# A change to a kernel

A Trainium2 kernel in Tile for eight cores. Each change is traced through the code before it is run; then its result is given, and at the end why.

## The inputs

From the reference program:

~~~python
D_MODEL = 1024
BATCH = 1
SEQ = 1024
DEPTH = 1
N_BRANCH = 4
BW = 256
EPS = 1e-6
RWKV_HEADS = 4
RWKV_HEAD = BW // RWKV_HEADS
RWKV_DECAY_LORA = 64
RWKV_A_LORA = 64
RWKV_SHIFT_WIDTH = 3 * BW + RWKV_DECAY_LORA + RWKV_A_LORA
RWKV_LN_EPS = 64e-5
HGRN_HEADS = 4
HGRN_EXPAND = BW // HGRN_HEADS
HGRN_VHEAD = BW // HGRN_HEADS
HGRN_CHUNK = 64
RET_HEADS = 4
RET_VHEAD = BW // RET_HEADS
RET_QKHEAD = RET_VHEAD // 2
RET_QK = RET_HEADS * RET_QKHEAD
RET_CHUNK = 128
ROPE_BASE = 10000.0
LRU_BLOCKS = 4
LRU_BLOCK = BW // LRU_BLOCKS
CONV_WIDTH = 4
LRU_C = 8.0
IN_SPLITS = (
    BW, BW, BW, RWKV_DECAY_LORA, RWKV_A_LORA, BW,
    BW, BW, BW, BW,
    RET_QK, RET_QK, BW, BW,
    BW, BW,
    N_BRANCH * D_MODEL,
)
IN_WIDTH = sum(IN_SPLITS)
kernel_name = "hybrid_rwkv7_hgrn2_retnet_rglru_trunk"
~~~

## The kernel

This version passes the check below. Parts that the changes do not touch are left out, as marked.

~~~python
import ml_dtypes
import numpy as np
import concourse.bass as bass
from concourse import mybir
BF = mybir.dt.bfloat16
F32 = mybir.dt.float32
U16 = mybir.dt.uint16
AF = mybir.ActivationFunctionType
OP = mybir.AluOpType
ds = bass.ds
HALO = 4
W = 128 + HALO
# ... lines 13 to 21 left out
        self.parts, self.at, self.n = [], {}, 0
    def add(self, name, arr):
        arr = np.asarray(arr, dtype=np.float64).reshape(128, -1)
        self.at[name] = (self.n, self.n + arr.shape[1])
        self.parts.append(arr)
        self.n += arr.shape[1]
    def array(self):
        return np.concatenate(self.parts, axis=1)
def _tables():
# ... lines 31 to 47 left out
    cb.add("id64", row % 64 == np.arange(64)[None, :])
    rot = np.zeros((128, 128))
    for o in range(128):
        d = o % 32
        if d < 16:
            rot[o + 16, o] = -1.0
        else:
            rot[o - 16, o] = 1.0
# ... lines 56 to 62 stand in the diff
    h = np.arange(4, dtype=np.float32)
    lg = np.log1p(-np.exp2(-5.0 - h)).astype(np.float64)
    lgp = lg[i // 32]
    inv = (1.0 / (10000.0 ** np.linspace(0.0, 1.0, 16, dtype=np.float32))).astype(np.float32)
    pc = np.zeros((8, 128, 4 * 128 + 2))
    for c in range(8):
        pos = (np.arange(128) + 128 * c).astype(np.float32)
        ang = (inv[(i % 32) % 16][:, None] * pos[None, :]).astype(np.float64)
# ... lines 71 to 79 left out
def kernel(tc, ins, outs):
    nc = tc.nc
    V, A, G, T = nc.vector, nc.scalar, nc.gpsimd, nc.tensor
    out = outs[0]
    cb, cu, pc, gC = _tables()
    id_d = nc.inline_tensor(np.eye(128).astype(ml_dtypes.bfloat16), name="idtab")
    cb_d = nc.inline_tensor(cb.array().astype(ml_dtypes.bfloat16), name="cbtab")
    cu_d = nc.inline_tensor(cu.array().astype(np.uint16), name="cutab")
    pc_d = nc.inline_tensor(pc.astype(ml_dtypes.bfloat16), name="pctab")
    gc_d = nc.inline_tensor(gC, name="gctab")
    from contextlib import ExitStack
    with ExitStack() as es:
        sb = es.enter_context(tc.sbuf_pool(name="sb", bufs=1))
        wk = es.enter_context(tc.sbuf_pool(name="wk", bufs=1))
        ps = es.enter_context(tc.psum_pool(name="ps", bufs=1))
        def S(shape, dt, name, tag=None):
            return sb.tile(shape, dt, name=name, tag=tag or name)
        def P2(name):
            return ps.tile([128, 512], F32, name=name, tag="mm", bufs=2)
        def PG(name):
            return ps.tile([128, 512], F32, name=name, tag="g", bufs=4)
        pid_sp = nc.sync.partition_id()
        pid_v = nc.vector.partition_id()
# ... lines 103 to 110 left out
        ident = identt[:]
# ... lines 112 to 115 left out
        win = ins["w_in"][0].rearrange("(k p) n -> p k n", p=128)
# ... lines 117 to 121 left out
        def load_ws(q):
            w = S([128, 8, 128], BF, "ws%d" % q)
            ws.append(w)
            return nc.sync.dma_start(w[:], win[:, :, ds(nc.sync.snap(offs[q] * 128), 128)])
        load_ws(0)
        PR = S([37, 128], BF, "PR")
        at = {}
        r = 0
        for key, n in (("rwkv_mu", 7), ("rwkv_w0", 2), ("rwkv_a0", 2), ("rwkv_kk", 2), ("rwkv_ka", 2), ("rwkv_rk", 2),
                       ("lru_lam", 2), ("lru_conv_w", 8), ("lru_conv_b", 2), ("lru_ba", 2), ("lru_bx", 2),
                       ("hgrn_norm_g", 2), ("ret_norm_g", 2)):
            src = ins[key][0]
            src = src.flatten().rearrange("(r c) -> r c", c=128)
            nc.sync.dma_start(PR[r:r + n, :], src)
            at[key] = r
            r += n
        lora = S([128, 256], BF, "lora")
# ... lines 139 to 145 stand in the diff
        xg = S([128, 2, 8, 4, 128], BF, "xg", tag="gH")
        modr = S([128, 8, 3], F32, "modr")
        dst = [S([128, 8, W], BF, "dst%d" % s) for s in range(3)]
        mgd = S([128, 8, 512], BF, "mgd")
        SRx = S([128, 8, 128], F32, "SRx")
        SR = SRx[:].bitcast(BF)
        SHx = S([128, 8, 102], F32, "SHx")
        SH = SHx[:].bitcast(BF)
        dram = es.enter_context(tc.tile_pool(name="dr", bufs=1, space=bass.MemoryType.DRAM))
        fin = dram.tile([8, 128, 1024], BF, name="fin")
        cc = es.enter_context(tc.collective(
            replica_groups=[list(range(8))],
            shared_outs=[xg[:], modr[:], dst[0][:], dst[1][:], dst[2][:], mgd[:], SRx[:], SHx[:], fin[:]], sems=10))
        def gather(i, o, src):
            inc = cc.remote_dma_broadcast_einops(o[:], src[:], remote_sem=cc.sems[i], repeat="R p f -> S p R f")
            cc.wait_inc(cc.sems[i], 16, acquire=[o[:]])
        def a2a(i, o, src):
            cc.remote_dma_broadcast_einops(o[:], src[:], remote_sem=cc.sems[i], rearrange="R p S f -> S p R f")
            cc.wait_inc(cc.sems[i], 16, acquire=[o[:]])
# ... lines 165 to 167 left out
        def zero_ps(t, n):
            T.matmul(t[:, 0:n], lhsT=zeros[:], rhs=CB[:, 0:n], start=True, stop=True, skip_group_check=True)
        def mm(o, l, r_, start=True, stop=True):
            T.matmul(o, lhsT=l, rhs=r_, start=start, stop=stop, skip_group_check=True)
        ALL = {mybir.EngineType.PE, mybir.EngineType.DVE, mybir.EngineType.Activation, mybir.EngineType.Pool}
        front = tc.manual_schedule(engines=ALL)
# ... lines 174 to 197 left out
        sends = []
        def share(i, o, src):
            cc.remote_dma_broadcast_einops(o, src, remote_sem=cc.sems[i], repeat="R p k t -> S p R k t")
            sends.append(cc.last_trigger)
        tps = [PG("xtp") for _ in range(2)]
        for hf in range(2):
# ... lines 204 to 206 left out
        for hf in range(2):
# ... lines 208 to 210 left out
        for i in range(3):
            for k in range(8):
                T.matmul(modp[:, i:i + 1], lhsT=wmod[:, k, 128 * i:128 * i + 128], rhs=sc[:, k:k + 1], start=(k == 0), stop=False, skip_group_check=True)
            T.matmul(modp[:, i:i + 1], lhsT=bm[0:1, 128 * i:128 * i + 128], rhs=one1[:], start=False, stop=True, skip_group_check=True)
        V.tensor_copy(mods[:], modp[:, 0:3])
        share(7, xg[:, 0], xl[:, 0])
        cc.remote_dma_broadcast_einops(modr[:], mods[:], remote_sem=cc.sems[0], repeat="R p f -> S p R f")
        share(8, xg[:, 1], xl[:, 1])
        last_send = sends[-1].ins
        cc.wait_inc(cc.sems[0], 16, acquire=[modr[:]])
        cc.wait_inc(cc.sems[7], 16, acquire=[xg[:, 0]])
# ... lines 222 to 256 stand in the diff
        G.memset(Sst[:, 0], 0.0)
        Sbd = S([128, 2, 128], BF, "Sbd")
        G.memset(Sbd[:], 0.0)
        Hbd = S([128, 2, 128], BF, "Hbd")
        G.memset(Hbd[:], 0.0)
        Rbd = S([128, 4, 64], BF, "Rbd")
        G.memset(Rbd[:], 0.0)
        LH = S([128, 2, 9], F32, "LH")
        G.memset(LH[:], 0.0)
        usrc = [S([128, 8, W], BF, "usrc%d" % s) for s in range(3)]
        for s in range(3):
            G.memset(usrc[s][:, 0, 0:HALO], 0.0)
        zf = S([128, 128], F32, "zf")
        G.memset(zf[:], 0.0)
# ... lines 271 to 301 stand in the diff
        def hn(k):
            return xg[:, k // 4, :, k % 4, :]
        def modulate(k):
            if k % 4 == 2:
                A.activation(hn(k), hn(k), AF.Identity, bias=md[:, k:k + 1], scale=gk[:, k:k + 1])
            else:
                V.tensor_scalar(hn(k), hn(k), gk[:, k:k + 1], md[:, k:k + 1], OP.mult, OP.add)
        halves = [[(P2 if q == 0 else PG)("u%d" % q) for _ in range(2)] for q in range(3)]
        def project(q, ks):
            for k in ks:
                for hf in range(2):
                    T.matmul(halves[q][hf][:].rearrange("p (r t) -> p r t", r=4), lhsT=ws[q][:, k, :], rhs=hn(k)[:, 4 * hf:4 * hf + 4, :], start=(k == 0), stop=(k == 7), skip_group_check=True)
        def features(q):
            u = usrc[q]
            for hf in range(2):
                o = u[:, 4 * hf:4 * hf + 4, HALO:W]
                i_ = halves[q][hf][:].rearrange("p (q t) -> p q t", q=4)
                if hf == 0:
                    A.copy(o, i_)
                else:
# ... lines 322 to 327 stand in the diff
        project(1, range(0, 2))
# ... lines 329 to 368 stand in the diff
        for p in range(2):
            V.tensor_tensor_scan(bt[:, p, 1:129], ones1[:, 0:128], lwt[:, 128 * p:128 * p + 128], 0.0, OP.mult, OP.add)
        E3 = S([128, 2, 129], F32, "E3")
# ... lines 372 to 623 stand in the diff
        bnp = PG("bnp")
        for p in range(2):
            mm(bnp[:, 2 * p:2 * p + 2], rk[:, p, :], cbs("ind2"))
        bon = wk.tile([128, 4, 64], F32, name="bon", tag="tf", bufs=8)
        V.tensor_tensor(bon[:], VT[:].rearrange("p (h d) -> p h d", h=4), bnp[:, 0:4].unsqueeze(2).to_broadcast([128, 4, 64]), OP.mult)
        bnf = S([128, 256], BF, "bnf")
        V.tensor_tensor(bnf[:], bon[:].rearrange("p h d -> p (h d)"), lnb[:], OP.add)
# ... lines 631 to 645 left out
        RS = S([128, 4, 128], BF, "RS")
# ... lines 647 to 660 left out
        for p in range(2):
            for hf in range(2):
                rows = slice(64 * hf, 64 * hf + 64)
# ... lines 664 to 683 left out
        for q in range(4):
            V.tensor_scalar(SG[:, 2 + q, :], SG[:, 2 + q, :], NG[:, q:q + 1], None, OP.mult)
        gtb = S([128, 8, 128], BF, "gtb")
        V.tensor_copy(gtb[:], md[:, 16:24].unsqueeze(2).to_broadcast([128, 8, 128]))
        gbc = S([128, 1024], BF, "gbc")
        for hf in range(2):
            gbp = PG("gbp")
# ... lines 691 to 699 stand in the diff
        SRf = SHx[:, :, 96:102]
        HRst = S([128, 8, 3, 64], F32, "HRst", tag="gA")
        G.memset(HRst[:, 0], 0.0)
        V.tensor_copy(MTbd[0:64, :, :, 0:64], SR[0:64, :, 0:128].rearrange("k c (p d) -> k c p d", p=2))
        V.tensor_copy(MTbd[64:128, :, :, 64:128], SR[64:128, :, 0:128].rearrange("k c (p d) -> k c p d", p=2))
        A.copy(Sst[:, 1], SR[:, 0, 128:256].rearrange("k (p d) -> k p d", p=2))
# ... lines 706 to 720 left out
        for hf in range(2):
            rows = slice(64 * hf, 64 * hf + 64)
            V.tensor_copy(Hbd[rows].rearrange("k p (a d) -> k p a d", a=2)[:, :, hf, :], HRst[rows, ds(pid_v, 1), 0:2, :].rearrange("k o p d -> k (o p) d"))
        for h in range(4):
            rows = slice(32 * h, 32 * h + 32)
            V.tensor_copy(Rbd[rows, h, :], HRst[rows, ds(pid_v, 1), 2, :].rearrange("k o d -> k (o d)"))
        for hf in range(2):
            rows = slice(64 * hf, 64 * hf + 64)
# ... lines 729 to 752 left out
        on = S([128, 512], BF, "on")
# ... lines 754 to 786 left out
        for hf in range(2):
# ... lines 788 to 790 left out
        for hf in range(2):
# ... lines 792 to 805 left out
        cc.remote_dma_broadcast_einops(fin[:], ob[:], remote_sem=cc.sems[6], repeat="R p f -> S R p f")
        cc.wait_inc(cc.sems[6], 16, acquire=[fin[:]])
# ... lines 808 to 810 left out
~~~

## The check

Each version is built for the chip and then run in the instruction-level simulator with its race detector on. The run must end, and the outputs must be finite and agree with the reference within bounds. A version can fail by a data race, a semaphore race, a deadlock, NaN or inf, wrong values, a read of memory that it has not written, or a refusal by the build. The simulator fills memory that was never written with NaN and refuses most reads of bytes that still belong to an earlier tile. Tile gives a tile its slot at its first write; tiles of one tag take their slots in the order in which the code first writes them, while other ready work may be reordered; a deadlock over slots is found when the kernel is built.

## Change 1, to the kernel above

~~~diff
--- before.py
+++ after.py
@@ -56,7 +56,8 @@
     cb.add("rot", rot)
     cu = _Pack()
     lt, le = row < col, row <= col
-    cu.add("bk", np.stack([lt, le, lt, le], axis=1))
+    cu.add("lt", lt)
+    cu.add("le", le)
     odd = (row % 2 == 1) & (col == row - 1)
     cu.add("m1", odd)
     cu.add("m1t", odd.T)
@@ -139,7 +140,11 @@
         nc.sync.dma_start(lora[0:64, :], ins["rwkv_w2"][0])
         nc.sync.dma_start(lora[64:128, :], ins["rwkv_a2"][0])
         load_ws(1)
+        load_ws(2)
         CB = S([128, cb.n], BF, "CB")
+        nc.sync.dma_start(CB[:], cb_d[:])
+        CU = S([128, cu.n], U16, "CU")
+        nc.sync.dma_start(CU[:], cu_d[:])
         def cbs(name):
             a, b = cb.at[name]
             return CB[:, a:b]
@@ -222,35 +227,11 @@
         cc.wait_inc(cc.sems[8], 16, acquire=[xg[:, 1]])
         lw = S([128, 2, 2, 128], BF, "lw")
         G.memset(lw[:], 0.0)
-        late = [load_ws(2), nc.sync.dma_start(CB[:], cb_d[:])]
-        CU = S([128, cu.n], U16, "CU")
-        late.append(nc.sync.dma_start(CU[:], cu_d[:]))
-        wl = S([128, 8, 512], BF, "wl", tag="gB")
-        late.append(nc.sync.dma_start(wl[:, :, 0:256], win[:, :, 1664:1920]))
-        late.append(nc.sync.dma_start(wl[:, :, 256:512], win[:, :, 2432:2688]))
-        wmg = S([128, 8, 512], BF, "wmg", tag="gD")
-        late.append(nc.sync.dma_start(wmg[:], win[:, :, ds(nc.sync.snap(pid_sp * 512 + 3456), 512)]))
-        PC = S([128, 514], BF, "PC")
-        late.append(nc.sync.dma_start(PC[:], pc_d[ds(pid_sp, 1), :, :].rearrange("o p f -> p (o f)")))
-        gCs = S([128, 1], F32, "gCs")
-        late.append(nc.sync.dma_start(gCs[:], gc_d[:]))
-        for gi, key in enumerate(("lru_wa", "lru_wx")):
-            wv = ins[key][0].rearrange("(p h) i j -> h i p j", h=2)
-            for hf in range(2):
-                late.append(nc.sync.dma_start(lw[64 * hf:64 * hf + 64, gi, :, 64 * hf:64 * hf + 64], wv[hf]))
-        lng = S([128, 256], BF, "lng")
-        late.append(nc.sync.dma_start(lng[:], ins["rwkv_ln_g"][0].partition_broadcast(128)))
-        lnb = S([128, 256], BF, "lnb")
-        late.append(nc.sync.dma_start(lnb[:], ins["rwkv_ln_b"][0].partition_broadcast(128)))
-        fg = S([128, 1024], BF, "fg")
-        late.append(nc.sync.dma_start(fg[:], ins["final_g"][:].partition_broadcast(128)))
-        for d in late:
-            tc.add_manual_dep(d.ins, last_send.name, mybir.DependencyInfo(mybir.DependencyClass.Sync, mybir.DependencyReason.DATA), reason="loads behind the hidden-state sends")
-        epsb = S([128, 1], F32, "epsb")
-        G.memset(epsb[:], 1e-6)
         G.memset(zeros[:], 0.0)
-        SC = S([128, 4, 4, 128], BF, "SC")
+        SC = S([128, 8, 128], BF, "SC")
         G.memset(SC[:], 0.0)
+        SCk = S([128, 4, 2, 128], BF, "SCk")
+        G.memset(SCk[:], 0.0)
         MTbd = S([128, 8, 2, 128], BF, "MTbd")
         G.memset(MTbd[:], 0.0)
         Sst = S([128, 8, 2, 64], BF, "Sst")
@@ -271,31 +252,14 @@
         ones1 = S([128, 256], BF, "ones1")
         G.memset(ones1[:], 1.0)
         G.memset(ones1[:, 128:129], 0.0)
-        D1 = S([128, 2, 2, 128], BF, "Dinit")
-        D1t = S([128, 2, 2, 128], BF, "Dtinit")
+        D1 = S([128, 4, 128], BF, "Dinit")
+        D1t = S([128, 4, 128], BF, "Dtinit")
         for t in (D1, D1t):
-            G.tensor_copy(t[:].rearrange("p a b c -> p (a b) c"), ident.unsqueeze(1).to_broadcast([128, 4, 128]))
+            V.tensor_copy(t[:], ident.unsqueeze(1).to_broadcast([128, 4, 128]))
         ngp = ps.tile([128, 1024], BF, name="ngp", tag="mm", bufs=2)
         T.transpose(ngp[:, 0:8], ngr[:], ident[0:8, 0:8])
         ngt = S([128, 8], F32, "ngt")
         V.tensor_copy(ngt[:], ngp[:, 0:8])
-        prp = ps.tile([128, 1024], BF, name="prp", tag="g", bufs=4)
-        T.transpose(prp[:, 0:37], PR[:], ident[0:37, 0:37])
-        PT = S([128, 37], F32, "PT")
-        V.tensor_copy(PT[:], prp[:, 0:37])
-        def par(key, i=0, n=1):
-            return PT[:, at[key] + i:at[key] + i + n]
-        HP = S([128, 8], F32, "HP")
-        V.tensor_scalar(HP[:, 0:4], PT[:, at["rwkv_w0"]:at["rwkv_w0"] + 4], 0.5, None, OP.mult)
-        V.tensor_scalar(HP[:, 4:8], PT[:, at["lru_ba"]:at["lru_ba"] + 4], 0.5, None, OP.mult)
-        KA = S([128, 4], F32, "KA")
-        V.tensor_scalar(KA[:, 0:2], par("rwkv_ka", 0, 2), 0.5, None, OP.mult)
-        V.tensor_scalar(KA[:, 2:4], par("rwkv_ka", 0, 2), -0.5, 1.0, OP.mult, OP.add)
-        NG = S([128, 4], F32, "NG")
-        V.tensor_scalar(NG[:], PT[:, at["hgrn_norm_g"]:at["hgrn_norm_g"] + 4], 0.5, None, OP.mult)
-        cwd = S([128, 8, 128], BF, "cwd")
-        for q in range(8):
-            V.tensor_scalar(cwd[:, q, :], ident, par("lru_conv_w", q), None, OP.mult)
         md = modr[:].rearrange("p r i -> p (r i)")
         gk = S([128, 8], F32, "gk")
         V.scalar_tensor_tensor(gk[:], md[:, 8:16], 1.0, ngt[:], OP.add, OP.mult)
@@ -322,6 +286,10 @@
                     V.tensor_copy(o, i_)
             V.tensor_copy(u[:, 1:8, 0:HALO], u[:, 0:7, 128:W])
             a2a(1 + q, dst[q], u)
+            return cc.last_trigger.ins
+        def after(send, *dmas):
+            for d in dmas:
+                tc.add_manual_dep(d.ins, send.name, mybir.DependencyInfo(mybir.DependencyClass.Sync, mybir.DependencyReason.DATA), reason="load behind an exchange")
         for k in range(4):
             modulate(k)
         project(0, range(0, 4))
@@ -329,40 +297,87 @@
         for k in range(4, 8):
             modulate(k)
         project(0, range(4, 8))
-        features(0)
+        sent = features(0)
+        wmg = S([128, 8, 512], BF, "wmg", tag="gD")
+        after(sent, nc.sync.dma_start(wmg[:], win[:, :, ds(nc.sync.snap(pid_sp * 512 + 3456), 512)]))
+        prp = ps.tile([128, 1024], BF, name="prp", tag="mm", bufs=2)
+        T.transpose(prp[:, 0:37], PR[:], ident[0:37, 0:37])
+        PT = S([128, 37], F32, "PT")
+        V.tensor_copy(PT[:], prp[:, 0:37])
+        def par(key, i=0, n=1):
+            return PT[:, at[key] + i:at[key] + i + n]
+        mud = S([128, 7, 2, 128], BF, "mud")
+        nmu = S([128, 7], F32, "nmu")
+        V.tensor_scalar(nmu[:], par("rwkv_mu", 0, 7), -1.0, None, OP.mult)
+        for q in (6, 2, 3, 0, 1, 4, 5):
+            V.tensor_scalar(mud[:, q, 0, :], ident, par("rwkv_mu", q), None, OP.mult)
+            V.tensor_scalar(mud[:, q, 1, :], ident, nmu[:, q:q + 1], None, OP.mult)
+        HP = S([128, 8], F32, "HP")
+        V.tensor_scalar(HP[:, 0:4], PT[:, at["rwkv_w0"]:at["rwkv_w0"] + 4], 0.5, None, OP.mult)
+        V.tensor_scalar(HP[:, 4:8], PT[:, at["lru_ba"]:at["lru_ba"] + 4], 0.5, None, OP.mult)
+        KA = S([128, 4], F32, "KA")
+        V.tensor_scalar(KA[:, 0:2], par("rwkv_ka", 0, 2), 0.5, None, OP.mult)
+        V.tensor_scalar(KA[:, 2:4], par("rwkv_ka", 0, 2), -0.5, 1.0, OP.mult, OP.add)
+        NG = S([128, 4], F32, "NG")
+        V.tensor_scalar(NG[:], PT[:, at["hgrn_norm_g"]:at["hgrn_norm_g"] + 4], 0.5, None, OP.mult)
+        cwd = S([128, 8, 128], BF, "cwd")
+        for q in range(8):
+            G.tensor_scalar(cwd[:, q, :], ident, par("lru_conv_w", q), None, OP.mult)
         project(1, range(2, 8))
-        features(1)
-        project(2, range(8))
-        hno = S([128, 8, 128], BF, "hno", tag="gM")
-        for hf in range(2):
-            V.tensor_copy(hno[:, 4 * hf:4 * hf + 4, :].unsqueeze(1), xg[:, hf, ds(pid_v, 1), :, :])
-        front.__exit__(None, None, None)
+        sent = features(1)
+        wl = S([128, 8, 512], BF, "wl", tag="gB")
+        PC = S([128, 514], BF, "PC")
+        gCs = S([128, 1], F32, "gCs")
+        after(sent, nc.sync.dma_start(wl[:, :, 0:256], win[:, :, 1664:1920]),
+              nc.sync.dma_start(wl[:, :, 256:512], win[:, :, 2432:2688]),
+              nc.sync.dma_start(PC[:], pc_d[ds(pid_sp, 1), :, :].rearrange("o p f -> p (o f)")),
+              nc.sync.dma_start(gCs[:], gc_d[:]))
+        for gi, key in enumerate(("lru_wa", "lru_wx")):
+            wv = ins[key][0].rearrange("(p h) i j -> h i p j", h=2)
+            for hf in range(2):
+                after(sent, nc.sync.dma_start(lw[64 * hf:64 * hf + 64, gi, :, 64 * hf:64 * hf + 64], wv[hf]))
+        project(2, range(0, 3))
         d0, d1, d2 = dst
         cur = slice(HALO, W)
+        prev = slice(HALO - 1, W - 1)
         SUMx = S([128, 128], F32, "SUMx")
         SUM = SUMx[:].bitcast(BF)
         SUHx = S([128, 102], F32, "SUHx")
         SUH = SUHx[:].bitcast(BF)
         SUHf = SUHx[:, 96:102]
-        DX = S([128, 7, 128], BF, "DX")
-        V.tensor_tensor(DX[:], d0[:, 0:7, HALO - 1:W - 1], d0[:, 0:7, cur], OP.subtract)
-        MX = S([128, 7, 128], BF, "MX")
-        for q in (6, 2, 3, 0, 1, 4, 5):
-            V.scalar_tensor_tensor(MX[:, q, :], DX[:, q, :], par("rwkv_mu", q), d0[:, q, cur], OP.mult, OP.add)
-        r_, k_, v_ = MX[:, 0:2, :], MX[:, 2:4, :], MX[:, 4:6, :]
-        features(2)
-        tw = S([64, 128], BF, "tw")
-        A.activation(tw[:], MX[0:64, 6, :], AF.Tanh)
-        zp = PG("zp")
-        for p in range(2):
-            mm(zp[:, 128 * p:128 * p + 128], lora[0:64, 128 * p:128 * p + 128], tw[:])
-        zp2 = PG("zp2")
-        for p in range(2):
-            mm(zp2[:, 128 * p:128 * p + 128], lora[64:128, 128 * p:128 * p + 128], MX[64:128, 6, :])
+        mxa, mxb = P2("mxa"), P2("mxb")
+        def shifted(o, q):
+            mm(o, ident, d0[:, q, cur], start=True, stop=False)
+            mm(o, mud[:, q, 0, :], d0[:, q, prev], start=False, stop=False)
+            mm(o, mud[:, q, 1, :], d0[:, q, cur], start=False, stop=True)
+        shifted(mxa[:, 256:384], 6)
+        for p in range(2):
+            shifted(mxa[:, 128 * p:128 * p + 128], 2 + p)
+        for p in range(4):
+            shifted(mxb[:, 128 * p:128 * p + 128], p if p < 2 else 2 + p)
+        k_ = mxa[:, 0:256].rearrange("p (a t) -> p a t", a=2)
+        tw = S([128, 128], BF, "tw")
+        A.activation(tw[0:64, :], mxa[0:64, 256:384], AF.Tanh)
+        V.tensor_copy(tw[64:128, :], mxa[64:128, 256:384])
+        kk0 = S([128, 2, 128], BF, "kk0")
+        ksq = S([128, 256], BF, "ksq")
+        for p in range(2):
+            A.activation(kk0[:, p, :], k_[:, p, :], AF.Identity, scale=par("rwkv_kk", p))
+            A.activation(ksq[:, 128 * p:128 * p + 128], k_[:, p, :], AF.Square, scale=par("rwkv_kk", p))
+        kkf = kk0[:].rearrange("p a b -> p (a b)")
+        zps = [PG("zp"), PG("zp")]
+        for p in range(2):
+            mm(zps[0][:, 128 * p:128 * p + 128], lora[0:64, 128 * p:128 * p + 128], tw[0:64, :])
+        for p in range(2):
+            mm(zps[1][:, 128 * p:128 * p + 128], lora[64:128, 128 * p:128 * p + 128], tw[64:128, :])
+        project(2, range(3, 8))
         th = S([128, 2, 2, 128], F32, "th")
-        for p in range(2):
-            A.activation(th[:, 0, p, :], zp[:, 128 * p:128 * p + 128], AF.Tanh, bias=HP[:, p:p + 1], scale=0.5)
-            A.activation(th[:, 1, p, :], zp2[:, 128 * p:128 * p + 128], AF.Tanh, bias=HP[:, 2 + p:3 + p], scale=0.5)
+        for g in range(2):
+            for p in range(2):
+                A.activation(th[:, g, p, :], zps[g][:, 128 * p:128 * p + 128], AF.Tanh, bias=HP[:, 2 * g + p:2 * g + p + 1], scale=0.5)
+        rv = S([128, 4, 128], BF, "rv")
+        A.copy(rv[:].rearrange("p a t -> p (a t)"), mxb[:])
+        r_, v_ = rv[:, 0:2, :], rv[:, 2:4, :]
         c_dec = -0.5 * float(np.exp(-0.5))
         lwt = wk.tile([128, 256], F32, name="lwt", tag="tf", bufs=8)
         V.tensor_scalar(lwt[:], th[:, 0].rearrange("p a b -> p (a b)"), 1.0, c_dec, OP.add, OP.mult)
@@ -372,252 +387,305 @@
         A.activation(E3[:], bt[:], AF.Exp)
         E2 = S([128, 2, 128], F32, "E2")
         A.activation(E2[:], bt[:, :, 1:129], AF.Exp, scale=-1.0)
-        kk0 = S([128, 2, 128], BF, "kk0")
-        for p in range(2):
-            V.tensor_scalar(kk0[:, p, :], k_[:, p, :], par("rwkv_kk", p), None, OP.mult)
-        ksq = S([128, 256], BF, "ksq")
-        kkf = kk0[:].rearrange("p a b -> p (a b)")
-        V.tensor_tensor(ksq[:], kkf, kkf, OP.mult)
         knp = PG("knp")
         for p in range(2):
             mm(knp[:, 2 * p:2 * p + 2], ksq[:, 128 * p:128 * p + 128], cbs("ind2"))
         rn = S([128, 4], F32, "rn")
         V.tensor_scalar(rn[:], knp[:, 0:4], 1e-24, None, OP.max)
         G.tensor_tensor(rn[:], rn[:], mh[:, 0:4], OP.pow)
+        kp = S([128, 2, 128], BF, "kp")
+        kf = S([128, 2, 128], BF, "kf")
+        for p in range(2):
+            V.tensor_scalar(kf[:, p, :], th[:, 1, p, :], KA[:, p:p + 1], KA[:, 2 + p:3 + p], OP.mult, OP.add)
+        V.tensor_tensor(kp[:], k_, kf[:], OP.mult)
         rnb = S([128, 4, 64], BF, "rnb")
         V.tensor_copy(rnb[:], rn[:].unsqueeze(2).to_broadcast([128, 4, 64]))
         rnp = PG("rnp")
         for p in range(2):
             mm(rnp[:, 128 * p:128 * p + 128], rnb[:, 2 * p:2 * p + 2, :].rearrange("p h d -> p (h d)"), ident)
-        vlp = P2("vlp")
-        for k in range(8):
-            T.matmul(vlp[:], lhsT=hno[:, k, :], rhs=wl[:, k, :], start=(k == 0), stop=(k == 7))
-        VL = S([128, 512], BF, "VL")
-        wb = S([128, 8, 1024], BF, "wb", tag="gX")
-        nc.sync.dma_start(wb[:], ins["w_branch"][0].rearrange("b (p q) n -> q (b p) n", q=128))
+        am = wk.tile([128, 2, 128], F32, name="am", tag="tf", bufs=8)
+        V.tensor_scalar(am[:], th[:, 1], -0.5, -0.5, OP.mult, OP.add)
         kk = S([128, 2, 128], BF, "kk")
         V.tensor_tensor(kk[:].rearrange("p a b -> p (a b)"), kkf, rnp[:, 0:256], OP.mult)
-        nka = S([128, 2, 128], BF, "nka")
-        am = wk.tile([128, 2, 128], F32, name="am", tag="tf", bufs=8)
-        V.tensor_scalar(am[:], th[:, 1], -0.5, -0.5, OP.mult, OP.add)
-        V.tensor_tensor(nka[:], kk[:], am[:], OP.mult)
-        kp = S([128, 2, 128], BF, "kp")
-        kf = S([128, 2, 128], BF, "kf")
-        for p in range(2):
-            V.tensor_scalar(kf[:, p, :], th[:, 1, p, :], KA[:, p:p + 1], KA[:, 2 + p:3 + p], OP.mult, OP.add)
-        V.tensor_tensor(kp[:], k_, kf[:], OP.mult)
         AR = S([128, 2, 2, 128], BF, "AR")
         V.tensor_tensor(AR[:, :, 0, :], kk[:], E3[:, :, 0:128], OP.mult)
-        V.tensor_tensor(AR[:, :, 1, :], r_, E3[:, :, 1:129], OP.mult)
+        nka = S([128, 2, 128], BF, "nka")
+        V.tensor_tensor(nka[:], kk[:], am[:], OP.mult)
         KB = S([128, 2, 2, 128], BF, "KB")
         V.tensor_tensor(KB[:, 0], nka[:], E2[:], OP.mult)
-        V.tensor_tensor(KB[:, 1], kp[:], E2[:], OP.mult)
-        KBh = S([128, 2, 2, 128], BF, "KBh")
-        for p in range(2):
-            V.tensor_scalar(KBh[:, :, p, :], KB[:, :, p, :], E3[:, p, 128:129], None, OP.mult)
-        tpp = ps.tile([128, 8, 128], BF, name="tpp", tag="g", bufs=4)
-        for p in range(2):
-            T.transpose(tpp[:, p, :], v_[:, p, :], ident)
-            T.transpose(tpp[:, 2 + p, :], AR[:, p, 0, :], ident)
-        tpq = ps.tile([128, 8, 128], BF, name="tpq", tag="g", bufs=4)
-        for p in range(2):
-            T.transpose(tpq[:, p, :], KBh[:, 0, p, :], ident)
-            T.transpose(tpq[:, 2 + p, :], KBh[:, 1, p, :], ident)
-        VT = S([128, 256], BF, "VT")
-        A.copy(VT[:], tpp[:, 0:2, :].rearrange("p a b -> p (a b)"))
-        AAV = S([128, 4, 2, 64], BF, "AAV")
-        V.tensor_copy(AAV[:, :, 0, :], tpp[:, 2:4, :].rearrange("p a (h d) -> p (a h) d", h=2))
-        BKt = S([128, 2, 4, 64], BF, "BKt")
-        A.copy(BKt[:].rearrange("p a h d -> p (a h d)"), tpq[:, 0:4, :].rearrange("p a b -> p (a b)"))
-        a0_, b0_ = cu.at["bk"]
-        bkm = CU[:, a0_:b0_]
-        m1 = CU[:, slice(*cu.at["m1"])]
-        m1t = CU[:, slice(*cu.at["m1t"])]
+        masks = {}
+        def hr(h):
+            return slice(64 * (h % 2), 64 * (h % 2) + 64), h // 2
+        def byhalf(t, hf):
+            return t.rearrange("p (a b) t -> p a b t", b=2)[:, :, hf]
+        for n in ("lt", "le", "m1", "m1t"):
+            a, b = cu.at[n]
+            masks[n] = CU[:, a:b].unsqueeze(1).to_broadcast([128, 2, 128])
+        sab = [PG("sab") for _ in range(2)]
         for hf in range(2):
             rows = slice(64 * hf, 64 * hf + 64)
-            ab = PG("aab")
-            for p in range(2):
-                mm(ab[:, 128 * p:128 * p + 128], AR[rows, p, 0, :], KB[rows, 0, p, :])
-            V.copy_predicated(D1[:, hf], m1.unsqueeze(1).to_broadcast([128, 2, 128]), ab[:, 0:256].rearrange("p (a b) -> p a b", a=2))
-        for p in range(2):
+            for p in range(2):
+                mm(sab[hf][:, 128 * p:128 * p + 128], KB[rows, 0, p, :], AR[rows, p, 0, :])
+            for p in range(2):
+                mm(sab[hf][:, 256 + 128 * p:384 + 128 * p], AR[rows, p, 0, :], KB[rows, 0, p, :])
+        for dst_, n, lo in ((SC[:, 0:4], "lt", 0), (D1[:], "m1", 256), (D1t[:], "m1t", 0)):
             for hf in range(2):
-                rows = slice(64 * hf, 64 * hf + 64)
-                h = 2 * p + hf
-                bk = PG("bk")
-                for w_ in range(2):
-                    mm(bk[:, 256 * w_:256 * w_ + 256], KB[rows, w_, p, :], AR[rows, p, :, :].rearrange("k a t -> k (a t)"))
-                V.copy_predicated(SC[:, h].rearrange("p a b -> p (a b)"), bkm, bk[:])
-                V.copy_predicated(D1t[:, hf, p, :], m1t, bk[:, 0:128])
-        avp = PG("avp")
-        for h in range(4):
-            mm(avp[:, 64 * h:64 * h + 64], SC[:, h, 2, :], VT[:, 64 * h:64 * h + 64])
-        A.copy(AAV[:, :, 1, :], avp[:, 0:256].rearrange("p (h d) -> p h d", h=4))
-        A.copy(VL[:], vlp[:])
+                V.copy_predicated(byhalf(dst_, hf), masks[n], sab[hf][:, lo:lo + 256].rearrange("p (a t) -> p a t", a=2))
+        features_done = features(2)
+        hno = S([128, 8, 128], BF, "hno", tag="gM")
+        for hf in range(2):
+            V.tensor_copy(hno[:, 4 * hf:4 * hf + 4, :].unsqueeze(1), xg[:, hf, ds(pid_v, 1), :, :])
+        front.__exit__(None, None, None)
+        mid = tc.manual_schedule(engines={mybir.EngineType.DVE, mybir.EngineType.Activation, mybir.EngineType.Pool})
+        mid.__enter__()
+        wb = S([128, 8, 1024], BF, "wb", tag="gX")
+        lng = S([128, 256], BF, "lng")
+        lnb = S([128, 256], BF, "lnb")
+        fg = S([128, 1024], BF, "fg")
+        after(features_done, nc.sync.dma_start(lng[:], ins["rwkv_ln_g"][0].partition_broadcast(128)),
+              nc.sync.dma_start(lnb[:], ins["rwkv_ln_b"][0].partition_broadcast(128)),
+              nc.sync.dma_start(wb[:], ins["w_branch"][0].rearrange("b (p q) n -> q (b p) n", q=128)),
+              nc.sync.dma_start(fg[:], ins["final_g"][:].partition_broadcast(128)))
         mgs = S([128, 8, 512], BF, "mgs", tag="gB")
+        box = {}
         def merge_gate(j):
             mp = P2("mgp")
             for k in range(8):
                 T.matmul(mp[:], lhsT=hn(k)[:, j, :], rhs=wmg[:, k, :], start=(k == 0), stop=(k == 7))
             A.copy(mgs[:, j, :], mp[:])
-        state = dict(Dc=D1, Dt=D1t)
-        def level(m):
-            am_ = wk.tile([128, 4, 128], BF, name="am_", tag="am_", bufs=2)
-            V.tensor_tensor(am_[:], SC[:, :, 0, :], cbs("inv%d" % m).unsqueeze(1).to_broadcast([128, 4, 128]), OP.mult)
-            Dc, Dt = state["Dc"], state["Dt"]
-            Dtf = Dt[:].rearrange("p a b t -> p (a b) t")
-            p1 = PG("p1")
-            P1 = wk.tile([128, 4, 128], BF, name="P1", tag="P1", bufs=2)
-            for q in range(4):
-                mm(p1[:, 128 * q:128 * q + 128], am_[:, 2 * (q % 2) + q // 2, :], Dc[:, q // 2, q % 2, :])
+        def off_block(m):
+            t = wk.tile([128, 4, 128], BF, name="offb", tag="offb", bufs=2)
+            V.tensor_tensor(t[:], SC[:, 0:4], cbs("inv%d" % m).unsqueeze(1).to_broadcast([128, 4, 128]), OP.mult)
+            box[m] = t
+        def level(m, fill_a=None, fill_b=None):
+            Dc, Dt, off = box["D"], box["Dt"], box[m]
+            with tc.high_priority():
+                p1 = PG("p1")
+                for h in range(4):
+                    mm(p1[:, 128 * h:128 * h + 128], off[:, h, :], Dc[:, h, :])
+                if m != 64:
+                    xx = PG("xx")
+                    mm(xx[:], ident, Dc[:].rearrange("p h t -> p (h t)"), start=True, stop=True)
+                xt = PG("xt")
+                mm(xt[:], ident, Dt[:].rearrange("p h t -> p (h t)"), start=True, stop=True)
+                P1 = wk.tile([128, 4, 128], BF, name="P1", tag="P1", bufs=2)
+                P1f = P1[:].rearrange("p q t -> p (q t)")
+                A.copy(P1f[:, 0:256], p1[:, 0:256])
+                V.tensor_copy(P1f[:, 256:512], p1[:, 256:512])
+                if m != 64:
+                    for h in range(4):
+                        mm(xx[:, 128 * h:128 * h + 128], Dt[:, h, :], P1[:, h, :], start=False, stop=True)
+                for h in range(4):
+                    mm(xt[:, 128 * h:128 * h + 128], P1[:, h, :], Dt[:, h, :], start=False, stop=True)
             if m != 64:
-                xx = PG("xx")
-                mm(xx[:], ident, Dc[:].rearrange("p a b t -> p (a b t)"), start=True, stop=True)
-            xt = PG("xt")
-            mm(xt[:], ident, Dt[:].rearrange("p a b t -> p (a b t)"), start=True, stop=True)
-            P1f = P1[:].rearrange("p q t -> p (q t)")
-            A.copy(P1f[:, 0:256], p1[:, 0:256])
-            V.tensor_copy(P1f[:, 256:512], p1[:, 256:512])
-            if m != 64:
-                for q in range(4):
-                    mm(xx[:, 128 * q:128 * q + 128], Dtf[:, q, :], P1[:, q, :], start=False, stop=True)
-                nD = wk.tile([128, 2, 2, 128], BF, name="nD", tag="nD", bufs=2)
-                A.copy(nD[:].rearrange("p a b t -> p (a b t)"), xx[:])
-                state["Dc"] = nD
-            for q in range(4):
-                mm(xt[:, 128 * q:128 * q + 128], P1[:, q, :], Dtf[:, q, :], start=False, stop=True)
-            nDt = wk.tile([128, 2, 2, 128], BF, name="nDt", tag="nDt", bufs=2)
-            V.tensor_copy(nDt[:].rearrange("p a b t -> p (a b t)"), xt[:])
-            state["Dt"] = nDt
+                off_block(2 * m)
+            if fill_a:
+                fill_a()
+            with tc.high_priority():
+                if m != 64:
+                    nD = wk.tile([128, 4, 128], BF, name="nD", tag="nD", bufs=2)
+                    A.copy(nD[:].rearrange("p h t -> p (h t)"), xx[:])
+                    box["D"] = nD
+                nDt = wk.tile([128, 4, 128], BF, name="nDt", tag="nDt", bufs=2)
+                V.tensor_copy(nDt[:].rearrange("p h t -> p (h t)"), xt[:])
+                box["Dt"] = nDt
+            if fill_b:
+                fill_b()
+        box["D"], box["Dt"] = D1, D1t
+        off_block(2)
+        V.tensor_tensor(AR[:, :, 1, :], r_, E3[:, :, 1:129], OP.mult)
+        V.tensor_tensor(KB[:, 1], kp[:], E2[:], OP.mult)
+        KBh = S([128, 2, 2, 128], BF, "KBh")
+        for p in range(2):
+            G.tensor_scalar(KBh[:, :, p, :], KB[:, :, p, :], E3[:, p, 128:129], None, OP.mult)
+        tpp = ps.tile([128, 8, 128], BF, name="tpp", tag="g", bufs=4)
+        for p in range(2):
+            T.transpose(tpp[:, p, :], v_[:, p, :], ident)
+            T.transpose(tpp[:, 2 + p, :], AR[:, p, 0, :], ident)
+        VT = S([128, 256], BF, "VT")
+        A.copy(VT[:], tpp[:, 0:2, :].rearrange("p a b -> p (a b)"))
+        AAV = S([128, 4, 2, 64], BF, "AAV")
+        A.copy(AAV[:, :, 0, :], tpp[:, 2:4, :].rearrange("p a (h d) -> p (a h) d", h=2))
         fr = [d0[:, 7, cur], d1[:, 2, cur]]
         qh = d1[:, 0:2, cur]
         fa = wk.tile([128, 2, 128], F32, name="fa", tag="tf", bufs=8)
-        for p in range(2):
-            A.activation(fa[:, p, :], fr[p], AF.Softplus, scale=-1.0)
         sp = S([128, 8], F32, "sp")
-        A.activation(sp[:, 0:2], par("lru_lam", 0, 2), AF.Softplus, scale=-1.0)
-        V.tensor_scalar(sp[:, 4:6], sp[:, 0:2], 4.0, None, OP.mult)
-        V.tensor_scalar(sp[:, 6:8], sp[:, 0:2], -4.0, None, OP.mult)
-        level(2)
-        merge_gate(0)
         khg = S([128, 2, 128], BF, "khg")
-        for p in range(2):
-            A.activation(khg[:, p, :], fr[p], AF.Tanh, scale=-0.5)
-        V.tensor_scalar(khg[:], khg[:], 0.5, 0.5, OP.mult, OP.add)
         Dl = S([128, 9, 2, 128], F32, "Dl", tag="gA")
-        for p in range(2):
-            V.tensor_tensor_scan(Dl[:, 8, p, :], ones1[:, 0:128], fa[:, p, :], 0.0, OP.mult, OP.subtract)
         b_ = Dl[:, 8]
-        G.tensor_tensor(Dl[:, 7], b_[:, :, 127:128].to_broadcast([128, 2, 128]), b_, OP.subtract)
-        xcp = PG("xcp")
-        for p in range(2):
-            for j in range(4):
-                T.matmul(xcp[:, 128 * p:128 * p + 128], lhsT=cwd[:, 2 * j + p, :], rhs=d1[:, 5 + p, HALO - 3 + j:HALO - 3 + j + 128], start=(j == 0), stop=(j == 3))
-        yc = S([128, 2, 128], BF, "yc")
-        for p in range(2):
-            A.activation(yc[:, p, :], xcp[:, 128 * p:128 * p + 128], AF.Identity, bias=par("lru_conv_b", p))
-        lgp = PG("lgp")
-        for gi in range(2):
-            for p in range(2):
-                q = 2 * gi + p
-                mm(lgp[:, 128 * q:128 * q + 128], lw[:, gi, p, :], yc[:, p, :])
-        level(4)
-        merge_gate(1)
-        lt = S([128, 2, 2, 128], F32, "lt")
-        for gi in range(2):
-            for p in range(2):
-                q = 2 * gi + p
-                A.activation(lt[:, gi, p, :], lgp[:, 128 * q:128 * q + 128], AF.Tanh, bias=HP[:, 4 + q:5 + q], scale=0.5)
         Dlf = Dl[:].rearrange("p a b c -> p (a b c)")
         El = S([128, 9, 2, 128], BF, "El")
         Elf = El[:].rearrange("p a b c -> p (a b c)")
-        A.activation(Elf[:, 1792:2304], Dlf[:, 1792:2304], AF.Exp)
         KE = S([128, 8, 2, 128], BF, "KE")
-        V.tensor_tensor(KE[:, 7], El[:, 7], khg[:], OP.mult)
-        V.tensor_copy(SUHf[:, 0:2], El[:, 8, :, 127])
-        level(8)
-        merge_gate(2)
+        yc = S([128, 2, 128], BF, "yc")
+        lt = S([128, 2, 2, 128], F32, "lt")
         la = wk.tile([128, 2, 128], F32, name="la", tag="tf", bufs=8)
         ltn = wk.tile([128, 2, 128], F32, name="ltn", tag="tf", bufs=8)
-        for p in range(2):
-            A.activation(la[:, p, :], lt[:, 0, p, :], AF.Exp, bias=sp[:, 6 + p:7 + p], scale=sp[:, 6 + p:7 + p])
-            A.activation(ltn[:, p, :], lt[:, 0, p, :], AF.Tanh, bias=sp[:, 4 + p:5 + p], scale=sp[:, 4 + p:5 + p])
         mult = wk.tile([128, 2, 128], F32, name="mult", tag="tf", bufs=8)
-        lden = wk.tile([128, 2, 128], F32, name="lden", tag="tf", bufs=8)
-        V.tensor_scalar(lden[:], ltn[:], 1.0, None, OP.add)
-        V.reciprocal(lden[:], lden[:])
-        V.scalar_tensor_tensor(mult[:], ltn[:], 2.0, lden[:], OP.mult, OP.mult)
-        rp = PG("rp")
-        qk = d1[:, 3:5, cur]
-        mm(rp[:, 0:256], cbs("rot"), qk)
+        lh = S([128, 2, 128], F32, "lh")
+        lA = S([128, 2, 128], F32, "lA")
         rq = S([128, 2, 128], BF, "rq")
-        rc = wk.tile([128, 2, 128], F32, name="rc", tag="tf", bufs=8)
-        G.tensor_tensor(rc[:], qk, PC[:, 0:256].rearrange("p (a b) -> p a b", a=2), OP.mult)
-        rsn = wk.tile([128, 2, 128], F32, name="rsn", tag="tf", bufs=8)
-        V.tensor_tensor(rsn[:].rearrange("p a b -> p (a b)"), rp[:, 0:256], PC[:, 256:512], OP.mult)
-        V.tensor_tensor(rq[:], rc[:], rsn[:], OP.add)
-        level(16)
-        merge_gate(3)
-        htp = ps.tile([128, 8, 128], BF, name="htp", tag="g", bufs=4)
-        for p in range(2):
-            T.transpose(htp[:, p, :], KE[:, 7, p, :], ident)
-        T.transpose(htp[:, 2, :], rq[:, 1, :], ident)
-        Kt = S([128, 384], BF, "Kt")
-        A.copy(Kt[:], htp[:, 0:3, :].rearrange("p a b -> p (a b)"))
-        A.activation(mult[:], mult[:], AF.Sqrt)
-        V.tensor_scalar(mult[:, :, 0:1], mult[:, :, 0:1], PC[:, 512:513], None, OP.max)
-        level(32)
-        merge_gate(4)
+        RS = S([128, 4, 128], BF, "RS")
+        VL = S([128, 512], BF, "VL")
+        def score_rb():
+            t = [PG("score") for _ in range(2)]
+            for hf in range(2):
+                rows = slice(64 * hf, 64 * hf + 64)
+                for p in range(2):
+                    mm(t[hf][:, 128 * p:128 * p + 128], KB[rows, 0, p, :], AR[rows, p, 1, :])
+                V.copy_predicated(byhalf(SC[:, 4:8], hf), masks["le"], t[hf][:, 0:256].rearrange("p (a t) -> p a t", a=2))
+        ltle = CU[:, cu.at["lt"][0]:cu.at["le"][1]].unsqueeze(1).to_broadcast([128, 2, 256])
+        def score_k(hf):
+            rows = slice(64 * hf, 64 * hf + 64)
+            t = PG("score")
+            for p in range(2):
+                mm(t[:, 256 * p:256 * p + 256], KB[rows, 1, p, :], AR[rows, p, :, :].rearrange("k a t -> k (a t)"))
+            V.copy_predicated(SCk[:].rearrange("p (a b) s t -> p a b (s t)", b=2)[:, :, hf], ltle, t[:].rearrange("p (a t) -> p a t", a=2))
+        for p in range(2):
+            A.activation(fa[:, p, :], fr[p], AF.Softplus, scale=-1.0)
+        A.activation(sp[:, 0:2], par("lru_lam", 0, 2), AF.Softplus, scale=-1.0)
+        def f2a():
+            score_k(0)
+        def f2b():
+            V.tensor_scalar(sp[:, 4:6], sp[:, 0:2], 4.0, None, OP.mult)
+            V.tensor_scalar(sp[:, 6:8], sp[:, 0:2], -4.0, None, OP.mult)
+            for p in range(2):
+                A.activation(khg[:, p, :], fr[p], AF.Tanh, scale=-0.5)
+                V.tensor_tensor_scan(Dl[:, 8, p, :], ones1[:, 0:128], fa[:, p, :], 0.0, OP.mult, OP.subtract)
+            G.tensor_tensor(Dl[:, 7], b_[:, :, 127:128].to_broadcast([128, 2, 128]), b_, OP.subtract)
+        def f4a():
+            score_k(1)
+            V.tensor_scalar(khg[:], khg[:], 0.5, 0.5, OP.mult, OP.add)
+            xcp = PG("xcp")
+            for p in range(2):
+                for j in range(4):
+                    T.matmul(xcp[:, 128 * p:128 * p + 128], lhsT=cwd[:, 2 * j + p, :], rhs=d1[:, 5 + p, HALO - 3 + j:HALO - 3 + j + 128], start=(j == 0), stop=(j == 3))
+            for p in range(2):
+                A.activation(yc[:, p, :], xcp[:, 128 * p:128 * p + 128], AF.Identity, bias=par("lru_conv_b", p))
+            lgp = PG("lgp")
+            for gi in range(2):
+                for p in range(2):
+                    q = 2 * gi + p
+                    mm(lgp[:, 128 * q:128 * q + 128], lw[:, gi, p, :], yc[:, p, :])
+            box["lgp"] = lgp
+        def f4b():
+            score_rb()
+            avp = PG("avp")
+            for h in range(4):
+                mm(avp[:, 64 * h:64 * h + 64], SCk[:, h, 0, :], VT[:, 64 * h:64 * h + 64])
+            A.copy(AAV[:, :, 1, :], avp[:, 0:256].rearrange("p (h d) -> p h d", h=4))
+            A.activation(Elf[:, 1792:2304], Dlf[:, 1792:2304], AF.Exp)
+        def lru_gate(gi):
+            for p in range(2):
+                q = 2 * gi + p
+                A.activation(lt[:, gi, p, :], box["lgp"][:, 128 * q:128 * q + 128], AF.Tanh, bias=HP[:, 4 + q:5 + q], scale=0.5)
+        def f8a():
+            lru_gate(0)
+            V.tensor_tensor(KE[:, 7], El[:, 7], khg[:], OP.mult)
+            V.tensor_copy(SUHf[:, 0:2], El[:, 8, :, 127])
+        def f8b():
+            lru_gate(1)
+            pass
+        def f16a():
+            A.activation(ltn[:, 0, :], lt[:, 0, 0, :], AF.Tanh, bias=sp[:, 4:5], scale=sp[:, 4:5])
+            A.activation(ltn[:, 1, :], lt[:, 0, 1, :], AF.Tanh, bias=sp[:, 5:6], scale=sp[:, 5:6])
+            rp = PG("rp")
+            qk = d1[:, 3:5, cur]
+            mm(rp[:, 0:256], cbs("rot"), qk)
+            rc = wk.tile([128, 2, 128], F32, name="rc", tag="tf", bufs=8)
+            G.tensor_tensor(rc[:], qk, PC[:, 0:256].rearrange("p (a b) -> p a b", a=2), OP.mult)
+            rsn = wk.tile([128, 2, 128], F32, name="rsn", tag="tf", bufs=8)
+            V.tensor_tensor(rsn[:].rearrange("p a b -> p (a b)"), rp[:, 0:256], PC[:, 256:512], OP.mult)
+            box["rc"], box["rsn"] = rc, rsn
+        def f16b():
+            for p in range(2):
+                A.activation(la[:, p, :], lt[:, 0, p, :], AF.Exp, bias=sp[:, 6 + p:7 + p], scale=sp[:, 6 + p:7 + p])
+            V.tensor_tensor(rq[:], box["rc"][:], box["rsn"][:], OP.add)
+        def f32a():
+            vlp = P2("vlp")
+            for k in range(8):
+                T.matmul(vlp[:], lhsT=hno[:, k, :], rhs=wl[:, k, :], start=(k == 0), stop=(k == 7))
+            A.copy(VL[:], vlp[:])
+            lden = wk.tile([128, 2, 128], F32, name="lden", tag="tf", bufs=8)
+            V.tensor_scalar(lden[:], ltn[:], 1.0, None, OP.add)
+            G.tensor_tensor(mult[:], ltn[:], lden[:], OP.divide)
+        def f32b():
+            htp = ps.tile([128, 8, 128], BF, name="htp", tag="g", bufs=4)
+            for p in range(2):
+                T.transpose(htp[:, p, :], KE[:, 7, p, :], ident)
+            T.transpose(htp[:, 2, :], rq[:, 1, :], ident)
+            Kt = S([128, 384], BF, "Kt")
+            A.copy(Kt[:], htp[:, 0:3, :].rearrange("p a b -> p (a b)"))
+            box["Kt"] = Kt
+        BKt = S([128, 2, 4, 64], BF, "BKt")
+        def f64a():
+            tpq = ps.tile([128, 8, 128], BF, name="tpq", tag="g", bufs=4)
+            for p in range(2):
+                T.transpose(tpq[:, p, :], KBh[:, 0, p, :], ident)
+                T.transpose(tpq[:, 2 + p, :], KBh[:, 1, p, :], ident)
+            A.copy(BKt[:].rearrange("p a h d -> p (a h d)"), tpq[:, 0:4, :].rearrange("p a b -> p (a b)"))
+        level(2, f2a, f2b)
+        level(4, f4a, f4b)
+        level(8, f8a, f8b)
+        level(16, f16a, f16b)
+        level(32, f32a, f32b)
+        level(64, f64a)
+        Dt = box["Dt"]
+        WU = S([128, 4, 2, 64], BF, "WU")
+        WUf = WU[:].rearrange("p h a d -> p (h a d)")
+        yp = ps.tile([128, 512], F32, name="yp", tag="y", bufs=1)
+        with tc.high_priority():
+            wup = PG("wup")
+            for h in range(4):
+                mm(wup[:, 128 * h:128 * h + 128], Dt[:, h, :], AAV[:, h].rearrange("p a d -> p (a d)"))
+            A.copy(WUf[:, 0:256], wup[:, 0:256])
+            V.tensor_copy(WUf[:, 256:512], wup[:, 256:512])
+            gp = PG("gp")
+            zero_ps(gp, 256)
+            for h in range(4):
+                rows, p = hr(h)
+                mm(gp[rows, 64 * p:64 * p + 64], BKt[:, 1, h, :], VT[:, 64 * h:64 * h + 64], start=False)
+                mm(gp[rows, 64 * p:64 * p + 64], BKt[:, 0, h, :], WU[:, h, 1, :], start=False)
+                mm(gp[rows, 128 + 64 * p:192 + 64 * p], WU[:, h, 0, :], BKt[:, 0, h, :], start=False)
+            A.copy(SUM[:, 128:256], gp[:, 0:128])
+            for p in range(2):
+                V.scalar_tensor_tensor(SUM[:, 64 * p:64 * p + 64], cbs("id64"), E3[:, p, 128:129], gp[:, 128 + 64 * p:192 + 64 * p], OP.mult, OP.add)
+        gather(5, SRx, SUMx)
+        A.activation(mult[:], mult[:], AF.Sqrt, scale=2.0)
         hg = PG("hg")
         for h in range(4):
             p, hf = h // 2, h % 2
-            mm(hg[64 * hf:64 * hf + 64, 64 * p:64 * p + 64], Kt[:, 64 * h:64 * h + 64], VL[:, 64 * h:64 * h + 64])
-            mm(hg[32 * h:32 * h + 32, 128:192], Kt[:, 256 + 32 * h:256 + 32 * h + 32], VL[:, 256 + 64 * h:256 + 64 * h + 64])
+            mm(hg[64 * hf:64 * hf + 64, 64 * p:64 * p + 64], box["Kt"][:, 64 * h:64 * h + 64], VL[:, 64 * h:64 * h + 64])
+            mm(hg[32 * h:32 * h + 32, 128:192], box["Kt"][:, 256 + 32 * h:256 + 32 * h + 32], VL[:, 256 + 64 * h:256 + 64 * h + 64])
         V.tensor_copy(SUH[:, 0:128], hg[:, 0:128])
         V.tensor_scalar(SUH[:, 128:192], hg[:, 128:192], gCs[:], None, OP.mult)
         iy = wk.tile([128, 2, 128], F32, name="iy", tag="tf", bufs=8)
         V.scalar_tensor_tensor(iy[:], lt[:, 1], 1.0, yc[:], OP.add, OP.mult)
+        for p in range(2):
+            V.tensor_tensor_scan(lA[:, p, :], la[:, p, :], zf[:], 1.0, OP.mult, OP.add)
+        V.tensor_scalar(mult[:, :, 0:1], mult[:, :, 0:1], PC[:, 512:513], None, OP.max)
         lu = wk.tile([128, 2, 128], F32, name="lu", tag="tf", bufs=8)
         V.scalar_tensor_tensor(lu[:], iy[:], 0.5, mult[:], OP.mult, OP.mult)
-        lh = S([128, 2, 128], F32, "lh")
-        lA = S([128, 2, 128], F32, "lA")
         for p in range(2):
             V.tensor_tensor_scan(lh[:, p, :], la[:, p, :], lu[:, p, :], 0.0, OP.mult, OP.add)
-            V.tensor_tensor_scan(lA[:, p, :], la[:, p, :], zf[:], 1.0, OP.mult, OP.add)
         V.tensor_copy(SUHf[:, 2:4], lA[:, :, 127])
         V.tensor_copy(SUHf[:, 4:6], lh[:, :, 127])
-        level(64)
-        Dt = state["Dt"]
-        wup = PG("wup")
-        for h in range(4):
-            mm(wup[:, 128 * h:128 * h + 128], Dt[:, h % 2, h // 2, :], AAV[:, h].rearrange("p a d -> p (a d)"))
-        WU = S([128, 4, 2, 64], BF, "WU")
-        A.copy(WU[:].rearrange("p h a d -> p (h a d)"), wup[:])
-        gp = PG("gp")
-        zero_ps(gp, 128)
-        mtp = PG("mtp")
+        gather(9, SHx, SUHx)
+        for j in range(8):
+            merge_gate(j)
+        a2a(4, mgd, mgs)
+        mid.__exit__(None, None, None)
+        QT = S([128, 2, 128], BF, "QT")
         qtp = PG("qtp")
-        yp = ps.tile([128, 512], F32, name="yp", tag="y", bufs=1)
         zero_ps(yp, 256)
         for h in range(4):
             p, hf = h // 2, h % 2
             rows = slice(64 * hf, 64 * hf + 64)
-            mm(gp[rows, 64 * p:64 * p + 64], BKt[:, 1, h, :], VT[:, 64 * h:64 * h + 64], start=False)
-            mm(gp[rows, 64 * p:64 * p + 64], BKt[:, 0, h, :], WU[:, h, 1, :], start=False)
-            mm(mtp[rows, 64 * p:64 * p + 64], WU[:, h, 0, :], BKt[:, 0, h, :])
-        A.copy(SUM[:, 128:256], gp[:, 0:128])
-        for p in range(2):
-            V.scalar_tensor_tensor(SUM[:, 64 * p:64 * p + 64], cbs("id64"), E3[:, p, 128:129], mtp[:, 64 * p:64 * p + 64], OP.mult, OP.add)
-        gather(5, SRx, SUMx)
-        gather(9, SHx, SUHx)
-        QT = S([128, 2, 128], BF, "QT")
-        for h in range(4):
-            p, hf = h // 2, h % 2
-            rows = slice(64 * hf, 64 * hf + 64)
-            mm(qtp[rows, 128 * p:128 * p + 128], WU[:, h, 0, :], SC[:, h, 1, :])
+            mm(qtp[rows, 128 * p:128 * p + 128], WU[:, h, 0, :], SC[:, 4 + h, :])
         V.tensor_tensor(QT[:], qtp[:, 0:256].rearrange("p (a b) -> p a b", a=2), AR[:, :, 1, :], OP.add)
         for h in range(4):
-            mm(yp[:, 64 * h:64 * h + 64], SC[:, h, 3, :], VT[:, 64 * h:64 * h + 64], start=False)
-            mm(yp[:, 64 * h:64 * h + 64], SC[:, h, 1, :], WU[:, h, 1, :], start=False)
+            mm(yp[:, 64 * h:64 * h + 64], SCk[:, h, 1, :], VT[:, 64 * h:64 * h + 64], start=False)
+            mm(yp[:, 64 * h:64 * h + 64], SC[:, 4 + h, :], WU[:, h, 1, :], start=False)
         rk = S([128, 2, 128], BF, "rk")
         for p in range(2):
             V.scalar_tensor_tensor(rk[:, p, :], r_[:, p, :], par("rwkv_rk", p), kp[:, p, :], OP.mult, OP.mult)
@@ -691,9 +759,6 @@
             for q in range(4):
                 mm(gbp[:, 128 * q:128 * q + 128], gtb[:, 4 * hf + q, :], ident)
             A.copy(gbc[:, 512 * hf:512 * hf + 512], gbp[:])
-        for j in range(5, 8):
-            merge_gate(j)
-        a2a(4, mgd, mgs)
         wo = S([128, 8, 1024], BF, "wo", tag="gH")
         nc.sync.dma_start(wo[:], ins["w_out"][0].rearrange("(k p) n -> p k n", p=128))
         mgf = mgd[:].rearrange("p r n -> p (r n)")
~~~

### Trace

1. Hunks in the diff's order.
 - Tables: `bk` (512 columns) becomes `lt` and `le` (128 each) in `CU`.
 - Loads: `load_ws(2)`, `CB` and `CU` go ahead of the sends.
 - Setup: the `late` list and `epsb` go. `SC` becomes [128,8,128] and `SCk` [128,4,2,128] is new. `D1`/`D1t` become [128,4,128], filled by DVE. The parameter block leaves the `g` tag.
 - `features` returns `cc.last_trigger.ins`; `after` is new.
 - Front: loads go behind exchanges; `prp` moves to tag `mm`. Token shift runs on PE with `mud` into `mxa`/`mxb` (tag `mm`), with `zps`, `rv`, and `features(2)` later.
 - Middle: a manual schedule for DVE, Activation and Pool; levels with fills; `gp` takes over `mtp`; `merge_gate` runs after both gathers.
 - The late merge gates go.

2. Loads and names. `sends[-1].ins` was already an instruction made from `cc.last_trigger`, so `return cc.last_trigger.ins` has the same kind, and `send.name` works. `after(sent, wmg)` waits on exchange 1's trigger. That trigger needs `ws0`, `xg`, `md` and `usrc[0]`, none of which is loaded by `after`. The loads behind trigger 2 (`wl`, `PC`, `gCs`, `lw`) are first needed in the middle section. No cycle. `G.memset(lw[:], 0.0)` precedes the `lw` loads, and Tile orders those overlapping writes.

3. Removed names. `epsb` has no reader in the printed lines of either version; the later norm code is left out, so this cannot be settled further. `DX`, `MX`, `state`, `zp`, `mtp` and `bkm` are read only in removed lines. `late`'s contents all reappear: `load_ws(2)`, `CB`, `CU`, `wl`, `wmg`, `PC`, `gCs`, `lw`, `lng`, `lnb`, `fg`.

4. Is the token shift equal? The old form is cur + mu·(prev − cur). The new one sums `ident`·cur, `mud[:, q, 0, :]`·prev and `mud[:, q, 1, :]`·cur, where `nmu` is −mu. `prev` is columns 3:131 and `cur` 4:132, as in `DX`. Equal.
 - `mxa` holds q = 2, 3, 6 and `mxb` holds q = 0, 1, 4, 5, so `rv[:, 0:2]` is r and `rv[:, 2:4]` is v.
 - Each `start=True` clears written-bits across the bank. The Trainium skill's PSUM page says bits go, not data, and each three-matmul group finishes before the next begins on PE. Finished columns are safe.
 - `mxa[:, 384:512]` is never written and never read.

5. LoRA part. `tw` rows 0:64 come from Tanh and rows 64:128 from a DVE copy. The matmuls use `lora` and `tw` on the same partitions, into two separate `zps` banks, so the two row tiles do not share a bank. `HP[:, 2 * g + p]` gives columns 0–3, as before. `kk0` is scale·k, and `ksq` is Square with the same scale. `kp` has one PSUM input (`k_`), as has `kk` (`rnp`). Legal.

6. PSUM slots in front, PE in code order.
 - `mm` (2): `ngp` is freed by the `ngt` copy, then both u0 tiles; `features(0)` frees them. Then `prp`, freed by the `PT` copy, then `mxa` and `mxb`.
 - `g` (4): u1 takes two, freed by `features(1)`; u2 takes two at `project(2, range(0, 3))`; `zps` takes the other two. `th` frees those; `knp` and `rnp` take them, freed by `rn` and `kk`. Then `sab` takes both, while u2 waits for `features(2)`.
 Four at most; nothing waits on later code.

7. Masks and head order. `byhalf` splits h = 2a + b and takes b = hf, leaving a = p. That matches `hr(h)` and the columns 128·p of `sab[hf]`. Columns 0:256 have KB as lhsT (rows are source times), so `lt` and `m1t` apply; columns 256:512 have AR as lhsT, so `m1` applies. These are the old pairings.
 - `ltle` spans the adjacent `lt` and `le`, 256 columns, matching (s t) in `SCk`.
 - Old SC indices 0, 1, 2, 3 become `SC[h]`, `SC[4+h]`, `SCk[h,0]`, `SCk[h,1]`; the `avp`, `qtp` and `yp` reads follow that map.
 - `SC` and `SCk` are zeroed beforehand, so masked-out entries are zero.

8. Levels. Old q = 2·hf + p with `am_` index 2·(q%2) + q//2, which is h; the new natural order agrees. `offb` has two slots: off2 and off4 in level 2; off8 in level 4 after off2's matmuls. At m = 32 it makes `inv64`; at m = 64 it makes none. `xx` and `xt` start with a whole-bank identity matmul, then add.

9. Can `g` deadlock in the middle, where DVE, Activation and Pool are fixed in code order? Taking live tiles in code order:
 - Level 2: `tpp` is already read; p1, xx, xt; p1 is freed by the two P1 copies; `score` makes three.
 - Level 4: xx, xt plus `score`, then `xcp`, then `lgp`: xx and xt are still held, while `score` has its reader earlier in code, and the `yc` reads of `xcp` also precede `lgp`. `lgp` stays.
 - `f4b`: `lgp`, two `score`, `avp`: four at most.
 - Level 8: `lgp`, p1, xx, xt: exactly four, all granted because `avp` was copied before. `f8a` and `f8b` open no `g` tile, and `lru_gate(1)` frees `lgp`.
 - Level 16: xx, xt, `rp`. Level 32: `htp` after xx, xt. Level 64: xt, `tpq`. Then `wup`, `gp`, `hg`.
 First writes keep code order, so `high_priority` cannot let a later p1 overtake `score`. No cycle.

10. Other tags. `tf` (8): lwt, am, fa, ltn, rc, rsn, la, lden, mult, iy, lu, bon. The ninth, `mult`, may reuse lwt, long read. `gB`: `mgs` is first written in `merge_gate(0)`, after `vlp` has consumed `wl` in `f32a`. `gH`: `wo` comes after the last `merge_gate` reads `xg`. `mm` in the middle: vlp, then mgp one at a time, each copied out.

11. Values in the LRU part. Old: sqrt(2·ltn/(1+ltn)). New: Pool divide, then `AF.Sqrt, scale=2.0`. Same. `mult` gets its max with `PC` after the root and before `lu`. `lA` and `lh` are scanned before the `SUHf` copies.

12. Pool operands. `cwd`, `KBh`, the divide and `rc` are all SBUF (`PT`, `E3`, `ltn`, `lden`, `d1`, `PC`), so the PSUM ban is respected.

13. `gp`. `zero_ps(gp, 256)` writes all four blocks and sets bits; every later matmul has `start=False`, including the former `mtp` part at 128 + 64·p. `SUM` columns 0:128 and 128:256 are both written before `gather(5, SRx, SUMx)`; `SUH` gets 0:192 plus six floats before `gather(9, SHx, SUHx)`. Semaphores 5, 9, 4 are each used once, in the same order on each core.

14. Space. `DX` and `MX` (3584 B) give way to `mud` (3584 B); SC plus SCk keep 4096 B; `rv` adds 1024 B and `CU` loses 512 B. Growth is small.

15. Weighing. No fault was found. The riskiest new access is `lgp` held across level 8, using all four `g` slots; `lru_gate(1)` and the earlier `A.copy(AAV[:, :, 1, :], ...)` close it. What remains open is `epsb` in left-out lines and the builder's handling of the second manual schedule. The forecast is a pass.

Verdict before the run: it passes the check (chance of passing: 77 in 100).

### Result

The version was refused by the build.

~~~text
AssertionError: tensor_tensor on nc.gpsimd: divide with in0 dt.float32, in1 dt.float32 and out dt.float32 has no Pool-engine datapath: with a floating-point out the Pool engine runs only pow, or add, subtract and mult on floating-point inputs (neuron-cc: NCC_IBIR766 "the Pool engine only supports pow/add/subtract/mult for float TensorTensor", or NCC_IXCG966 / NCC_IXCG083 when in0 is a 32- or 64-bit integer); use nc.vector.tensor_tensor
~~~

## Trying a fix

The build refuses a `tensor_tensor` on `nc.gpsimd` with `divide` and float32 on both inputs and the output; for a floating-point output Pool runs only pow, add, subtract and mult. The one matching line is in `f32a`, added by the change: `G.tensor_tensor(mult[:], ltn[:], lden[:], OP.divide)`. All three tiles are `F32`. Steps 11 and 12 checked its value and its memory, not its operation. A repair that keeps the later Sqrt as it is must leave `ltn`/(1 + `ltn`) in `mult`, since that Sqrt supplies the factor 2 by `scale=2.0`. The kernel before the change took `V.reciprocal(lden[:], lden[:])` and multiplied. Restoring that reciprocal and letting Pool multiply keeps the product on Pool and uses no other new operation. The other printed Pool `tensor_tensor` calls use pow, subtract and mult.

~~~diff
--- before.py
+++ after.py
@@ -609,5 +609,6 @@
             lden = wk.tile([128, 2, 128], F32, name="lden", tag="tf", bufs=8)
             V.tensor_scalar(lden[:], ltn[:], 1.0, None, OP.add)
-            G.tensor_tensor(mult[:], ltn[:], lden[:], OP.divide)
+            V.reciprocal(lden[:], lden[:])
+            G.tensor_tensor(mult[:], ltn[:], lden[:], OP.mult)
         def f32b():
             htp = ps.tile([128, 8, 128], BF, name="htp", tag="g", bufs=4)
~~~

Pool now multiplies float32, an operation the message allows, and DVE repeats an in-place reciprocal that passed before. `lden` is at least 1 up to rounding, so no division by zero arises. No tile or slot is added: `mult` is still the ninth `tf` tile and may follow the long-read `lwt`. The remaining risk is a fault hidden by the early refusal: `epsb` in left-out lines, SBUF space, or slots under the second manual schedule. Chance of passing: 85 in 100.

The patched version passed the check.

The run confirms that the divide was what the build refused, and that the check accepts the reciprocal followed by a Pool multiply; the patched version was not run on a chip. The patch cures the fault. It gives up the one-instruction quotient: the reciprocal returns to DVE, while the product stays on Pool. The forecast's worries about `epsb`, space and slots did not come true under this check. The printed code shows no other place to mend.

## Why change 1 failed

The rule that decides the case comes from the build's message: with a floating-point output, Pool's `tensor_tensor` runs only pow, or add, subtract and mult on floating-point inputs. Before the change the quotient was formed wholly on DVE, the product by `V.scalar_tensor_tensor(mult[:], ltn[:], 2.0, lden[:], OP.mult, OP.mult)`, so no division was asked of Pool. The refusal comes while the kernel is built, before anything is simulated.

On a chip. The build refuses this version, so no program exists and nothing reaches a chip.

The trace in hindsight. Step 12 went wrong. It listed "the divide" among Pool operands that "are all SBUF" and closed on "the PSUM ban is respected". Only the memory was tested; that Pool can execute `OP.divide` on floats was assumed. Step 11 had already passed the line with "Pool divide, then `AF.Sqrt, scale=2.0`. Same.", which checks the arithmetic alone, and step 15 concluded "No fault was found".

The printed code showed a move of the operation: the removed lines took the reciprocal on `V`, and the added line put a division on `G`. Divide was the one new kind among the printed Pool `tensor_tensor` operations, so it needed a rule naming it before the line could be passed.

The arithmetic of step 11 holds, and the patched version still relies on it: it keeps `scale=2.0` in the later Sqrt and passes.

To carry over. When a change moves elementwise work to Pool or merges several DVE instructions into one Pool instruction, check the ALU operation with its dtypes as well as the operands' memory: for a Pool tensor_tensor with a floating-point output the build accepts only pow, or add, subtract and mult on floating-point inputs, and it refuses any other operation, divide among them.
